# A change to a kernel

A Trainium2 kernel in raw Bass. Each change is traced through the code before it is run; then its result is given, and at the end why.

## The inputs

From the reference program:

~~~python
D_MODEL = 1024
BATCH = 1
SEQ = 512
DEPTH = 1
N_HEADS = 8
N_KV = 2
GQ = N_HEADS // N_KV
HD = 64
Q_WIDTH = N_HEADS * HD
KV_WIDTH = N_KV * HD
WINDOW = 128
BLK = 128
N_FGROUPS = 4
FG_DIM = 128
F_WIDTH = N_FGROUPS * FG_DIM
N_BUCKETS = 32
MAX_DIST = 128
D_FF = 2816
EPS = 1e-6
NEG = -1e30
IN_WIDTH = Q_WIDTH + 2 * KV_WIDTH + F_WIDTH + 2 * D_MODEL
kernel_name = "hybrid_window_gqa_fnet_gated_macaron"
_drawn_inputs = setup_inputs
def setup_inputs(seed: int = 0) -> dict:
    key = jax.random.key(seed)
    ks = jax.random.split(key, 20)
    f32 = jnp.float32
    def w(k, shape, fan_in):
        return jax.random.normal(k, shape, f32) * (fan_in ** -0.5)
    def gain(k, shape):
        return 1.0 + 0.02 * jax.random.normal(k, shape, f32)
    return {
        "x": jax.random.normal(ks[0], (BATCH, SEQ, D_MODEL), f32),
        "g_ffn1": gain(ks[1], (DEPTH, D_MODEL)),
        "w_up1": w(ks[2], (DEPTH, D_MODEL, 2 * D_FF), D_MODEL),
        "w_down1": w(ks[3], (DEPTH, D_FF, D_MODEL), D_FF),
        "g_mix": gain(ks[4], (DEPTH, D_MODEL)),
        "w_in": w(ks[5], (DEPTH, D_MODEL, IN_WIDTH), D_MODEL),
        "b_gate": 0.01 * jax.random.normal(ks[6], (DEPTH, 2 * D_MODEL), f32),
        "sink": 0.5 * jax.random.normal(ks[7], (DEPTH, N_HEADS), f32),
        "rel_bias": 0.5 * jax.random.normal(ks[8], (N_BUCKETS, N_HEADS), f32),
        "w_branch_a": w(ks[9], (DEPTH, Q_WIDTH, D_MODEL), Q_WIDTH),
        "w_branch_b": w(ks[10], (DEPTH, F_WIDTH, D_MODEL), F_WIDTH),
        "w_out": w(ks[11], (DEPTH, D_MODEL, D_MODEL), D_MODEL),
        "g_ffn2": gain(ks[12], (DEPTH, D_MODEL)),
        "w_up2": w(ks[13], (DEPTH, D_MODEL, 2 * D_FF), D_MODEL),
        "w_down2": w(ks[14], (DEPTH, D_FF, D_MODEL), D_FF),
        "g_final": gain(ks[15], (D_MODEL,)),
    }
def setup_inputs(seed=0):
    import zlib
    import numpy as np
    out = dict(_drawn_inputs(seed))
    spreads = {}
    factors = {'g_ffn1': 6.11,
     'g_mix': 7.208,
     'b_gate': 64.0,
     'sink': 8.0,
     'g_ffn2': 7.717,
     'g_final': 8.168}
    for name, (base, spread) in spreads.items():
        noise = np.random.default_rng([zlib.crc32(name.encode()), seed]).standard_normal(out[name].shape)
        drawn = base * np.exp(spread * noise) if base else spread * noise
        out[name] = __import__('jax').numpy.asarray(drawn.astype(out[name].dtype))
    for name, factor in factors.items():
        out[name] = (out[name] * factor).astype(out[name].dtype)
    return out
~~~

## The kernel

This version passes the check below. Parts that the changes do not touch are left out, as marked.

~~~python
from contextlib import ExitStack
import numpy as np
import concourse.bass as bass
from concourse import mybir
F32 = mybir.dt.float32
F32R = mybir.dt.float32r
ACT = mybir.ActivationFunctionType
ALU = mybir.AluOpType
P = 128
SEQ, D_MODEL, D_FF = 512, 1024, 2816
N_HEADS, N_KV, HD = 8, 2, 64
GQ = N_HEADS // N_KV
BLK = WINDOW = 128
N_BUCKETS, MAX_DIST = 32, 128
N_FGROUPS, FG_DIM = 4, 128
Q_WIDTH, KV_WIDTH, F_WIDTH = N_HEADS * HD, N_KV * HD, N_FGROUPS * FG_DIM
EPS, NEG = 1e-6, -1e30
DK = D_MODEL // P
FK = D_FF // P
TB = SEQ // P
SLOTS = 4
BANKS = 4
DOWN_TILES = [list(range(14, 20)), list(range(2, 8)), list(range(8, 14)), [0, 1, 20, 21]]
DOWN_PARTS = [len(tiles) for tiles in DOWN_TILES]
assert sorted(sum(DOWN_TILES, [])) == list(range(FK)) and len(DOWN_PARTS) == SLOTS
DIRECT = 4
VECTOR_SUMS = 2
PAIRS = FK - DIRECT
assert DIRECT % 2 == 0 and PAIRS % 2 == 0
UP_GRANULES = 2 * DIRECT + SLOTS * PAIRS
G_UP = [0, None]
G_DOWN = [UP_GRANULES, None]
G_F = G_DOWN[0] + SLOTS * DK
G_K = G_F + N_FGROUPS
G_V, G_Q = G_K + 1, G_K + 2
G_B = G_Q + GQ
G_A = G_B + 2 * DK
G_OUT = G_A + 2 * DK
G_UP[1] = G_OUT + DK
G_DOWN[1] = G_UP[1] + UP_GRANULES
G_WIN = [g + 2 * DIRECT for g in G_UP]
G_END = G_DOWN[1] + SLOTS * DK
O_UP = [0, None]
O_DOWN = [2 * DIRECT, None]
O_F = O_DOWN[0] + DK
O_K = O_F
O_V, O_Q = O_K + 1, O_K + 2
O_B = O_Q + GQ
O_A = O_B + 2 * DK
O_OUT = O_A + 2 * DK
# ... lines 51 to 53 left out
B_SUM, B_RSTD = [4, 0, 4, 4], [5, 1, 5]
B_F, B_POS, B_COS, B_SIN, B_VT = [4, 5, 6, 7], [4, 5], 6, 7, 3
B_S = 4
B_PT, B_O = [2, 6], 3
B_B = [0, 1, 7]
HALF = SEQ // 2
T_B11, T_2, T_B21, T_4, T_1, T_3, T_B22, T_B12 = range(8)
T_HI_ORDER = [T_B11, T_1, T_B21, T_2, T_4, T_3, T_B22]
T_LO_ORDER = [T_B11, T_2, T_B21, T_4, T_1, T_3, T_B22]
HK = DK // 2
G0, G1, G2, G3 = range(4)
W_X, W_Y = [4, 5], [6, 7]
CONV = [7, 8, 9, 1, 2, 3, 4, 5, 6, 0, 10]
NHALF = SEQ // 2
TP = TB // 2
CH_AT = 2 * TP * NHALF
TABLE = CH_AT + 2 * FG_DIM
C_ALL, S_ODD, S_EVEN = slice(P, P + NHALF + 2), slice(0, P), slice(P + NHALF + 1, 2 * NHALF)
FILL = 8
X_SCALAR = [("h", 0), ("w", 0), ("h", 1), ("c", 0), ("h", 2), ("h", 3), ("h", 4), ("h", 5), ("h", 6), ("h", 7),
            ("w", 1), ("s", 0), ("s", 1), ("s", 2), ("s", 3), ("w", 2), ("w", 3), ("w", 4), ("d", 0), ("w", 5)]
X_VECTOR = [("h", 0), ("w", 0), ("x", 0), ("h", 1), ("h", 2), ("h", 3), ("h", 4), ("h", 5), ("h", 6), ("h", 7),
            ("x", 6), ("w", 1), ("x", 1), ("x", 2), ("x", 3), ("x", 4), ("x", 5), ("x", 7), ("v", 0), ("w", 2),
            ("w", 3), ("w", 4), ("d", 0), ("w", 5)]
NREL = 2 * WINDOW + 1
ROWS = 4 * DK + 2 * DK
def t5_buckets():
    rel = np.arange(-WINDOW, WINDOW + 1)
    half = N_BUCKETS // 2
    max_exact = half // 2
    n = np.abs(rel)
    n_safe = np.maximum(n, 1).astype(np.float32)
    large = max_exact + (np.log(n_safe / max_exact) / np.log(MAX_DIST / max_exact)
                         * (half - max_exact)).astype(np.int32)
    large = np.minimum(large, half - 1)
    return (rel > 0).astype(np.int32) * half + np.where(n < max_exact, n, large)
# ... lines 90 to 103 left out
def window(nb):
    blocks = [TB - 1 - j for j in (nb + 1, nb, nb - 1) if 0 <= j < TB]
    return blocks, blocks[0] - (TB - 2 - nb)
MIXER_TENSOR = """
# ... lines 108 to 125 left out
MIXER_SCALAR = """
# ... lines 127 to 135 left out
MIXER_VECTOR = """
# ... lines 137 to 151 left out
def mixer_schedule(order):
    words = [step.split() for step in order.replace("\n", " ").split(";") if step.strip()]
    return [(kind, *map(int, numbers)) for kind, *numbers in words]
def granule_tiles(g):
    for down in G_DOWN:
        if down <= g < down + SLOTS * DK:
            return DOWN_PARTS[(g - down) % SLOTS]
    if G_B <= g < G_A and (g - G_B) % SLOTS >= 2 or G_A <= g < G_OUT and (g - G_A) % 2:
        return GQ
    return DK
def landed(g):
    return 16 * (g // SLOTS + 1 - PAIRS * sum(g >= down for down in G_DOWN))
def window_count(q, group):
    if group == G3:
        return SLOTS * (q + 1) - (q == PAIRS - 1)
    if group == G0:
        return SLOTS * q - 1 if q else 0
    return SLOTS * q + group
def turn_index(u, b):
    return sum(len(window(v // N_KV)[0]) for v in range(u)) + b
def build(nc, io):
# ... lines 173 to 179 left out
    bias_rows = nc.dram_tensor("bias_rows", [N_HEADS, SEQ], F32, kind="Internal").ap()
    with ExitStack() as ctx:
        base = 16512
        at = [base]
        TILE_AT = SEQ * 4
        def place(name, shape, dt, offset=None):
            here = at[0] if offset is None else offset
            size = int(np.prod(shape[1:])) * 4
            t = nc.alloc_sbuf_tensor_at(name, shape, dt, offset=here)
            if offset is None:
                at[0] = here + (size + 31) // 32 * 32
            return t, here, (size + 31) // 32 * 32
# ... lines 192 to 257 left out
        def reuse(name, shape, dt):
            t, where, size = place(name, shape, dt, here[0])
            here[0] += size
            assert here[0] <= act_end
            return t, where
# ... lines 263 to 283 left out
        banks = [ctx.enter_context(nc.psum_tensor(f"bank{i}", [P, SEQ], F32)) for i in range(8)]
        def sem(name):
            return ctx.enter_context(nc.semaphore(name))
# ... lines 287 to 296 left out
        w_hi_ready, h_hi_ready, sq_ready = sem("w_hi_ready"), sem("h_hi_ready"), sem("sq_ready")
# ... lines 298 to 317 left out
        mixed, m_lo_ready, scaled_dve = sem("mixed"), sem("m_lo_ready"), sem("scaled_dve")
        w_used, turned, bias_done = sem("w_used"), sem("turned"), sem("bias_done")
        gain_turned = sem("gain_turned")
        sum_done, rstd_done, v_turned = sem("sum_done"), sem("rstd_done"), sem("v_turned")
# ... lines 322 to 332 left out
        def tile(t, m):
            if isinstance(m, int):
                return t[:, m * SEQ:(m + 1) * SEQ]
            return t[:, bass.ds(m * SEQ, SEQ)]
        def h_of(n):
            return (h_hi, h_lo) if n == NORM_MIX else (hf_hi, hf_lo)
        def z_bank(r, p):
            return (O_DOWN[r] + p) % BANKS
        def pair_slot(r, group):
            return (G_WIN[r] + group) % SLOTS
        def halves(ap):
            return ap.rearrange("p (b t) -> p b t", b=2)
        def x_bank(m):
            return [2, 3, 4, 5, 6, 7, 1, 2][m]
        def uv_of(i):
            return uv_t[:, i, :] if i < 3 else ub_t[:, :]
        def group_of_four(t, slot, kk):
            return t[:, slot, N_FGROUPS * kk:N_FGROUPS * (kk + 1), :].rearrange("p f n -> p (f n)")
        def half_rows(v):
            return slice(v * HD, (v + 1) * HD)
        q_of = [qo_hi, qo_lo]
        def last_bank(h):
            return (O_DOWN[1] + DK - 1 + h) % BANKS
        def gain(n, m):
            if isinstance(m, int):
                return consts[:, n * DK + m:n * DK + m + 1]
            return consts[:, bass.ds(m + n * DK, 1)]
        @block.sync
        def _(sp):
            def load(g, dst, src, it=0, n=0):
                if g >= SLOTS or n:
                    sp.wait_ge(w_lo_ready, g - SLOTS + 1 + n * it)
                sp.dma_start(dst, src).then_inc(raw_landed[g % SLOTS], 16)
            def up(r, it, j, n=0):
                g = G_UP[r] + j
                col = it * (2 * P) + (j // 2) * P + (j % 2) * D_FF
                cols = slice(col, col + P) if isinstance(it, int) else bass.ds(sp.snap(col), P)
                load(g, raw[:, g % SLOTS, :, :], w_up[r][:, :, cols], it, n)
            def window_loads(r, q, it=0):
                if q == 1:
                    sp.wait_ge(w_lo_ready, G_WIN[r])
                elif q:
                    sp.wait_ge(w_lo_ready, G_WIN[r] + window_count(q - 2, G1) + 1 + 2 * SLOTS * it)
                for a, group, at_, row in ((0, G0, 0, 0), (0, G1, 0, HK), (1, G1, HK, HK), (1, G3, HK, 0)):
                    col = (DIRECT + q) * P + a * D_FF + 2 * P * it
                    cols = slice(col, col + P) if isinstance(it, int) else bass.ds(sp.snap(col), P)
                    sp.dma_start(pair_raw[q % 2][:, pair_slot(r, group), at_:at_ + HK, :],
                                 w_up[r][:, row:row + HK, cols]).then_inc(pair_landed[q % 2], 16)
            def down(r, m, j, n=0):
                g = G_DOWN[r] + j
                cols = slice(m * P, (m + 1) * P) if isinstance(m, int) else bass.ds(sp.snap(m * P), P)
                if j < SLOTS - 1:
                    k0, nk = DOWN_TILES[j][0], DOWN_PARTS[j]
                    load(g, raw[:, g % SLOTS, 0:nk, :], w_down[r][:, k0:k0 + nk, cols], m, n)
                else:
                    k0, k1 = DOWN_TILES[j][0], DOWN_TILES[j][2]
                    load(g, raw[:, g % SLOTS, 2:4, :], w_down[r][:, k1:k1 + 2, cols], m, n)
                    cols = slice(m * P, (m + 1) * P) if isinstance(m, int) else bass.ds(sp.snap(m * P), P)
                    sp.dma_start(raw[:, g % SLOTS, 0:2, :], w_down[r][:, k0:k0 + 2, cols]).then_inc(down_second, 16)
# ... lines 392 to 397 left out
            for r in range(2):
# ... lines 399 to 405 left out
                if r == 1:
                    sp.wait_ge(w_used, G_UP[1])
                window_loads(r, 0)
                window_loads(r, 1)
# ... lines 410 to 461 left out
        def _(act):
            def copy(dst, src, scale=1.0):
                return nc.scalar.activation(dst, src, ACT.Copy, scale=scale)
            def split_hi(g, it=0, n=0):
                s, static = g % SLOTS, isinstance(it, int)
                nk = granule_tiles(g + n * it if static else g)
                act.wait_ge(raw_landed[s], landed(g) + 4 * n * it)
                if static and G_Q <= g + n * it < G_Q + GQ:
                    act.wait_ge(q_second[g + n * it - G_Q], 16)
                full = g + n * it if static else g
                for r, at_down in enumerate(G_DOWN):
                    if at_down <= full < at_down + SLOTS * DK and g % SLOTS == SLOTS - 1:
                        turn_ = (full - at_down) // SLOTS + (0 if static else it * (n // SLOTS))
                        act.wait_ge(down_second, turn_ * 16 + (16 * (DK * r + 1)))
                at_a = g - G_A if not static or n == 0 else g + n * it - G_A
                if 0 <= at_a < 2 * DK and at_a % 2:
                    turn_ = at_a // SLOTS + (0 if static else it)
                    act.wait_ge(a_second[at_a % SLOTS // 2], 16 * turn_ + 16)
                if g >= SLOTS:
                    act.wait_ge(w_used, g - SLOTS + 1 + n * it)
                copy(w_hi[:, s, 0:nk, :], raw[:, s, 0:nk, :]).then_inc(w_hi_ready, 1)
            def square_free(n, m):
                if not isinstance(m, int) or m >= 3:
                    act.wait_ge(sum_added, m + ((DK - 1) * (n - 1) - 2))
            def residual(n, m, odd, first=False):
                if n < NORM_FINAL:
                    copy(tile(h_of(n)[0], m), tile(xT, m), scale=gain(n, m)).then_inc(h_hi_ready, 1)
                else:
                    copy(gate_t[odd][:, :], tile(xT, m), scale=gain(n, m)).then_inc(h_hi_ready, 1)
                square(tile(xT, m), odd, first)
            def square(src, odd, first):
                nc.scalar.activation(ssum[:, :] if first else sq[:, odd, :], src, ACT.Square).then_inc(sq_ready, 1)
# ... lines 494 to 504 left out
            def diagonal_hi(n):
                act.wait_ge(rinv_ready, n + 1)
                for t in range(TB):
                    last = copy(diag_hi[:, t * P:(t + 1) * P], ident[:, :], scale=rinv[:, t:t + 1])
                last.then_inc(diag_hi_ready, 1)
            def x_hi(m):
                act.wait_ge(turned, m + 1)
                copy(tile(hf_hi, m), banks[x_bank(m)][:, :], scale=gain(NORM_FFN1, m)).then_inc(h_hi_ready, 1)
            def constants():
                act.wait_ge(bias_done, 1)
                copy(consts[:, DK:ROWS], banks[1][:, 0:ROWS - DK]).then_inc(consts_ready, 1)
                act.wait_ge(fills_ready, 3)
                copy(bias_row[:, P - 1:P - 1 + NREL], banks[1][0:N_HEADS, ROWS:ROWS + NREL]).then_inc(row_ready, 1)
                act.wait_ge(consts_ready, 1)
            def x_square(t):
                if t == 0:
                    for c in range(4):
                        act.wait_ge(x_landed[c], 16)
                else:
                    act.wait_ge(rows_squared, t)
                nc.scalar.activation(sq[:, :, :].rearrange("p a b -> p (a b)"), x_rows[:, t, :], ACT.Square,
                                     accum_out=row_squares[:, t:t + 1]).then_inc(rows_squared, 1)
# ... lines 527 to 537 left out
            def direct_hi(r, j):
                split_hi(G_UP[r] + j)
            def silu(r, d):
                act.wait_ge(out_read, O_UP[r] + 2 * d + 1)
                nc.scalar.activation(gate_t[d % 2][:, :], gate_t[d % 2][:, :], ACT.Silu).then_inc(silu_ready, 1)
            def direct_pairs(r):
                if r == 1:
                    direct_hi(r, 4)
                    diagonal_hi(NORM_FFN2)
                    direct_hi(r, 5)
                silu(r, 0)
                direct_hi(r, 6)
                silu(r, 1)
                direct_hi(r, 7)
                t_rounded(r, T_B11)
                if r == 0:
                    act.wait_ge(row_ready, 1)
                    act.dma_start(bias_rows, bias_row[:, :]).then_inc(bias_stored, 16)
                t_rounded(r, T_1)
                t_rounded(r, T_B21)
                group_hi(r, 0, G0)
                t_rounded(r, T_2)
                silu(r, 2)
                group_hi(r, 0, G1)
                t_rounded(r, T_4)
                t_rounded(r, T_3)
                silu(r, 3)
                group_hi(r, 0, G2)
                t_rounded(r, T_B22)
            def t_rounded(r, t):
                act.wait_ge(normed, 2 * HK * r + (HK if t in (T_B11, T_1) else 2 * HK))
                if t in (T_1, T_2, T_4, T_3):
                    act.wait_ge(t_formed, 4 * r + 1 + [T_1, T_2, T_4, T_3].index(t))
                copy(t_hi[:, t, :, :], t_sum[:, t, :, :]).then_inc(t_hi_ready, 1)
            def group_hi(r, q, group, it=0):
                slot = pair_slot(r, group)
                nk = HK if group == G3 else DK
                if group == G0:
                    act.wait_ge(s2_ready, PAIRS * r + q + 1 + 2 * it)
                elif group == G1:
                    act.wait_ge(pair_landed[q % 2], 64 * (PAIRS // 2 * r + q // 2 + 1) + 64 * it)
                elif group == G2:
                    act.wait_ge(s13_ready, 2 * (PAIRS * r + q + 1) + 4 * it)
                else:
                    act.wait_ge(s4_ready, PAIRS * r + q + 1 + 2 * it)
                count = G_WIN[r] + window_count(q, group)
                act.wait_ge(w_used, count - SLOTS + 1 + (1 if q == 1 and group == G0 else 0) + 2 * SLOTS * it)
                copy(w_hi[:, slot, 0:nk, :], pair_raw[q % 2][:, slot, 0:nk, :]).then_inc(w_hi_ready, 1)
            def first_product(r, q, it=0):
                act.wait_ge(p1_done, PAIRS * r + q + 1 + 2 * it)
                if q >= 2:
                    act.wait_ge(u3_ready, PAIRS * r + q - 1 + 2 * it)
                copy(p1_t[:, q % 2, :], banks[W_X[q % 2]][:, 0:HALF]).then_inc(p1_ready, 1)
            def silu_c11(r, q, it=0):
                act.wait_ge(c11_done, PAIRS * r + q + 1 + 2 * it)
                if q == 0:
                    act.wait_ge(product_ready, DIRECT * (r + 1))
                if q >= 2:
                    act.wait_ge(win_ready, PAIRS * r + q - 1 + 2 * it)
                nc.scalar.activation(gate_t[q % 2][:, 0:HALF], banks[W_X[q % 2]][:, 0:HALF],
                                     ACT.Silu).then_inc(c11_read, 1)
            def silu_c12(r, q, it=0):
                act.wait_ge(c12_ready, PAIRS * r + q + 1 + 2 * it)
                nc.scalar.activation(gate_t[q % 2][:, HALF:SEQ], gate_t[q % 2][:, HALF:SEQ],
                                     ACT.Silu).then_inc(gates_ready, 1)
            def pair_frame(r, q, it=0):
                group_hi(r, q, G2, it) if q else None
                first_product(r, q, it)
                group_hi(r, q + 1, G0, it)
                if q:
                    silu_c12(r, q - 1, it)
                group_hi(r, q, G3, it)
                silu_c11(r, q, it)
                group_hi(r, q + 1, G1, it)
            def a_rounded(r, c):
                tiles = slice(2 * c * SEQ, (2 * c + 2) * SEQ)
                if c < 6:
                    act.wait_ge(w_used, G_WIN[r] + window_count(PAIRS - 1, [G0, G0, G1, G1, G2, G2][c]) + 1)
                elif c == 6:
                    act.wait_ge(w_used, G_DOWN[r] + 1)
                else:
                    act.wait_ge(w_lo_ready, G_WIN[r] + window_count(PAIRS - 2, G3) + 1)
                if 2 * c + 1 >= DIRECT:
                    act.wait_ge(win_ready, PAIRS * r + 2 * c + 2 - DIRECT)
                else:
                    act.wait_ge(product_ready, DIRECT * r + 2 * c + 2)
                copy(a_hi[:, tiles], a_t[:, tiles]).then_inc(a_hi_ready, 1)
            def last_pair(r):
                q, g = PAIRS - 1, G_DOWN[r]
                group_hi(r, q, G2)
                a_rounded(r, CONV[0])
                first_product(r, q)
                a_rounded(r, CONV[1])
                silu_c12(r, q - 1)
                group_hi(r, q, G3)
                split_hi(g)
                a_rounded(r, CONV[2])
                a_rounded(r, CONV[3])
                silu_c11(r, q)
                split_hi(g + 1)
                for i in (4, 5, 6):
                    a_rounded(r, CONV[i])
                split_hi(g + 2)
                for i in (7, 8, 9):
                    a_rounded(r, CONV[i])
                silu_c12(r, q)
                act.wait_ge(w_used, g + 1)
                split_hi(g + 3)
                a_rounded(r, CONV[10])
            def turned_rows(m, odd):
                act.wait_ge(y_turned, m + 1)
                dst = y_rows[:, :, m * P:(m + 1) * P] if isinstance(m, int) else y_rows[:, :, bass.ds(m * P, P)]
                copy(dst, banks[6 + odd][:, :].rearrange("p (t d) -> p t d", t=TB)).then_inc(y_rows_ready, 1)
            def ffn_down(r, it, first=False, last=False, n=2 * SLOTS):
                for j in range(2):
                    g, m = G_DOWN[r] + SLOTS * j, 2 * it + j
                    ahead = not (r == 1 and last and j == 1)
                    if ahead:
                        for i in range(3):
                            split_hi(g + SLOTS + i, it, n)
                    if r == 1 and not (first and j == 0):
                        turned_rows(m - 1, 1 - j)
                    if not ahead:
                        break
                    nrm = NORM_MIX if r == 0 else NORM_FINAL
                    square_free(nrm, m)
                    act.wait_ge(out_read, O_DOWN[r] + j + 1 + 2 * it)
                    residual(nrm, m, j, first and j == 0)
                    if ahead:
                        split_hi(g + SLOTS + 3, it, n)
            for r in range(2):
                direct_pairs(r)
                pair_frame(r, 0)
                with act.Fori(0, PAIRS // 2 - 1) as it:
                    pair_frame(r, 1, it)
                    pair_frame(r, 2, it)
                last_pair(r)
                if r == 0:
                    act.wait_ge(consts_ready, 1)
                ffn_down(r, 0, first=True)
                with act.Fori(1, DK // 2 - 1) as it:
# ... lines 679 to 778 left out
                def mix(pair, n=SLOTS):
                    for i in range(2):
                        m = 2 * pair + i
                        split_hi(G_A + 2 * i + SLOTS, pair, n)
                        act.wait_ge(out_read, O_A + 2 * i + 1 + n * pair)
                        b = 4 * DK
                        b_gate = consts[:, b + m:b + m + 1] if isinstance(m, int) else consts[:, bass.ds(m + b, 1)]
                        nc.scalar.activation(gate_t[i][:, :], gate_t[i][:, :], ACT.Sigmoid,
                                             bias=b_gate).then_inc(gate_ready, 1)
                        split_hi(G_A + 2 * i + 1 + SLOTS, pair, n)
                        act.wait_ge(mixed, m + 1)
                        copy(tile(m_hi, m), up_t[i][:, :]).then_inc(m_hi_ready, 1)
# ... lines 791 to 817 left out
        def _(dve):
            vec = nc.vector
            def split_lo(g, it=0, n=0):
                s = g % SLOTS
                nk = granule_tiles(g + n * it if isinstance(it, int) else g)
                dve.wait_ge(w_hi_ready, g + 1 + n * it)
                vec.tensor_tensor(w_lo[:, s, 0:nk, :], raw[:, s, 0:nk, :], w_hi[:, s, 0:nk, :].bitcast(F32),
                                  ALU.subtract).then_inc(w_lo_ready, 1)
            def lo(dst, full, hi):
                return vec.tensor_tensor(dst, full, hi.bitcast(F32), ALU.subtract)
            def new_h_lo(n, m):
                dve.wait_ge(h_hi_ready, m + (DK * n + 1))
                hi_t, lo_t = h_of(n)
                vec.scalar_tensor_tensor(out=tile(lo_t, m), in0=tile(xT, m), scalar=gain(n, m),
                                         in1=tile(hi_t, m).bitcast(F32), op0=ALU.mult,
                                         op1=ALU.subtract).then_inc(h_lo_ready, 1)
            def norm_factors(n):
                mean(n)
                diagonal(n)
                factors(n)
            def diagonal(n):
                dve.wait_ge(rinv_ready, n + 1)
                dve.wait_ge(diag_hi_ready, n + 1)
                for t in range(TB):
                    block = slice(t * P, (t + 1) * P)
                    last = vec.scalar_tensor_tensor(out=diag_lo[:, block], in0=ident[:, :], scalar=rinv[:, t:t + 1],
                                                    in1=diag_hi[:, block].bitcast(F32), op0=ALU.mult, op1=ALU.subtract)
                last.then_inc(diag_lo_ready, 1)
            def factors(n):
                dve.wait_ge(rstd_done, n + 1)
                vec.tensor_copy(rstd[:, :], banks[B_RSTD[n]][:, :]).then_inc(rstd_ready, 1)
                dve.wait_ge(rstd_ready, n + 1)
            def mean(n, blocks=(0, TB), nth=0):
                t0, t1 = blocks
                dve.wait_ge(sum_done, n + nth)
                vec.tensor_scalar(var[:, t0:t1], banks[B_SUM[n]][:, 2 * t0:2 * t1:2], 1.0 / D_MODEL, EPS, ALU.mult,
                                  ALU.add).then_inc(var_ready, 1)
# ... lines 855 to 874 left out
            def direct_lo(r, j):
                split_lo(G_UP[r] + j)
            def gate(r, d):
                dve.wait_ge(w_used, G_UP[r] + 2 * d + 1)
                vec.tensor_tensor(gate_t[d % 2][:, :], banks[(O_UP[r] + 2 * d) % BANKS][:, :], rstd[:, :],
                                  ALU.mult).then_inc(out_read, 1)
            def up(r, d):
                dve.wait_ge(w_used, G_UP[r] + 2 * d + 2)
                vec.tensor_tensor(up_t[d % 2][:, :], banks[(O_UP[r] + 2 * d + 1) % BANKS][:, :], rstd[:, :],
                                  ALU.mult).then_inc(out_read, 1)
            def swish(r, d):
                dve.wait_ge(out_read, O_UP[r] + 2 * d + 2)
                dve.wait_ge(silu_ready, DIRECT * r + d + 1)
                vec.tensor_tensor(tile(a_t, d), gate_t[d % 2][:, :], up_t[d % 2][:, :],
                                  ALU.mult).then_inc(product_ready, 1)
            def direct_pairs(r):
# ... lines 891 to 920 left out
                t_rest(r, T_B21)
                group_lo(r, 0, G0)
                gate(r, 3)
                t_rest(r, T_4)
                group_lo(r, 0, G1)
                t_rest(r, T_1)
                sums(r, 1)
                up(r, 3)
                group_lo(r, 0, G2)
                t_rest(r, T_3)
                u2(r, 0)
                group_lo(r, 1, G0)
                t_rest(r, T_B22)
                swish(r, 3)
            def normed_h(n, m):
                left, right = (T_B11, T_B12) if m < HK else (T_B21, T_B22)
                dst = t_sum[:, left:right + 1:right - left, m % HK, :]
                vec.scalar_tensor_tensor(out=dst, in0=halves(tile(xT, m)), scalar=gain(n, m), in1=halves(rstd[:, :]),
                                         op0=ALU.mult, op1=ALU.mult).then_inc(normed, 1)
            def t_difference(r, i):
                to, one, two = ((T_1, T_B12, T_B11), (T_2, T_B22, T_1), (T_4, T_B21, T_2), (T_3, T_B22, T_B12))[i]
                dve.wait_ge(normed, 2 * HK * r + (HK if to == T_1 else 2 * HK))
                if i in (1, 2):
                    dve.wait_ge(t_formed, 4 * r + i)
                vec.tensor_tensor(t_sum[:, to, :, :], t_sum[:, one, :, :], t_sum[:, two, :, :],
                                  ALU.subtract).then_inc(t_formed, 1)
            def t_rest(r, t):
                users = {T_B11: 1, T_1: 2, T_2: 3, T_B21: 3, T_4: 3, T_3: 4, T_B22: 4}
                dve.wait_ge(t_formed, 4 * r + users[t])
                dve.wait_ge(t_hi_ready, len(T_HI_ORDER) * r + T_HI_ORDER.index(t) + 1)
                lo(t_lo[:, t, :, :], t_sum[:, t, :, :], t_hi[:, t, :, :]).then_inc(t_lo_ready, 1)
            def sums(r, q, it=0):
                blk = pair_raw[q % 2]
                a11, a22 = blk[:, pair_slot(r, G0), 0:HK, :], blk[:, pair_slot(r, G1), HK:DK, :]
                a21, s13 = blk[:, pair_slot(r, G3), HK:DK, :], blk[:, pair_slot(r, G2), :, :]
                dve.wait_ge(pair_landed[q % 2], 64 * (PAIRS // 2 * r + q // 2 + 1) + 64 * it)
                vec.tensor_tensor(s13[:, HK:DK, :], a11, a21, ALU.subtract).then_inc(s13_ready, 1)
                vec.tensor_tensor(s13[:, 0:HK, :], a21, a22, ALU.add).then_inc(s13_ready, 1)
                if isinstance(it, int) and q < VECTOR_SUMS:
                    a12, s2 = blk[:, pair_slot(r, G1), 0:HK, :], blk[:, pair_slot(r, G0), HK:DK, :]
                    dve.wait_ge(s13_ready, 2 * (PAIRS * r + q) + 1)
                    vec.tensor_tensor(s2, a22, s13[:, HK:DK, :], ALU.subtract).then_inc(s2_ready, 1)
                    dve.wait_ge(s2_ready, PAIRS * r + q + 1)
                    vec.tensor_tensor(blk[:, pair_slot(r, G3), 0:HK, :], a12, s2, ALU.subtract).then_inc(s4_ready, 1)
            def group_lo(r, q, group, it=0):
                slot = pair_slot(r, group)
                nk = HK if group == G3 else DK
                if group == G1:
                    dve.wait_ge(s4_ready, PAIRS * r + q + 1 + 2 * it)
                dve.wait_ge(w_hi_ready, G_WIN[r] + window_count(q, group) + 1 + 2 * SLOTS * it)
                vec.tensor_tensor(w_lo[:, slot, 0:nk, :], pair_raw[q % 2][:, slot, 0:nk, :],
                                  w_hi[:, slot, 0:nk, :].bitcast(F32), ALU.subtract).then_inc(w_lo_ready, 1)
            def u2(r, q, it=0):
                dve.wait_ge(p1_ready, PAIRS * r + q + 1 + 2 * it)
                dve.wait_ge(w_used, G_WIN[r] + window_count(q, G0) + 1 + 2 * SLOTS * it)
                vec.tensor_tensor(u2_t[:, q % 2, :], banks[W_Y[q % 2]][:, 0:HALF], p1_t[:, q % 2, :],
                                  ALU.add).then_inc(u2_ready, 1)
            def c2(r, q, it=0):
                dve.wait_ge(w_used, G_WIN[r] + window_count(q, G2) + 1 + 2 * SLOTS * it)
                vec.tensor_tensor(u3_t[:, :], banks[W_Y[q % 2]][:, 0:HALF], p1_t[:, q % 2, :],
                                  ALU.add).then_inc(u3_ready, 1)
                dve.wait_ge(u3_ready, PAIRS * r + q + 1 + 2 * it)
                vec.tensor_tensor(halves(up_t[q % 2][:, :]), halves(banks[z_bank(r, q % 2)][:, :]),
                                  u3_t[:, :].unsqueeze(1).broadcast_to([P, 2, HALF]), ALU.add).then_inc(z_read, 1)
            def c12(r, q, it=0):
                dve.wait_ge(u2_ready, PAIRS * r + q + 1 + 2 * it)
                dve.wait_ge(w_used, G_WIN[r] + window_count(q, G3) + 1 + (q == PAIRS - 1) + 2 * SLOTS * it)
                vec.tensor_tensor(gate_t[q % 2][:, HALF:SEQ], banks[z_bank(r, q % 2)][:, HALF:SEQ], u2_t[:, q % 2, :],
                                  ALU.add).then_inc(c12_ready, 1)
            def swiglu(r, q, it=0):
                dve.wait_ge(z_read, PAIRS * r + q + 1 + 2 * it)
                dve.wait_ge(gates_ready, PAIRS * r + q + 1 + 2 * it)
                dve.wait_ge(c11_read, PAIRS * r + q + 1 + 2 * it)
                vec.tensor_tensor(tile(a_t, DIRECT + q + 2 * it), gate_t[q % 2][:, :], up_t[q % 2][:, :],
                                  ALU.mult).then_inc(win_ready, 1)
            def pair_frame(r, q, it=0):
                if q:
                    c2(r, q - 1, it)
                    sums(r, q + 1, it)
                    group_lo(r, q, G2, it)
                if q:
                    u2(r, q, it)
                    c12(r, q - 1, it)
                    group_lo(r, q + 1, G0, it)
                group_lo(r, q, G3, it)
                if q:
                    swiglu(r, q - 1, it)
                group_lo(r, q + 1, G1, it)
            def a_rest(r, i):
                tiles = slice(2 * CONV[i] * SEQ, (2 * CONV[i] + 2) * SEQ)
                dve.wait_ge(a_hi_ready, len(CONV) * r + i + 1)
                lo(a_lo[:, tiles], a_t[:, tiles], a_hi[:, tiles]).then_inc(a_lo_ready, 1)
            def last_pair(r):
                q, g = PAIRS - 1, G_DOWN[r]
                c2(r, q - 1)
                group_lo(r, q, G2)
                a_rest(r, 0)
                u2(r, q)
                a_rest(r, 1)
                c12(r, q - 1)
                group_lo(r, q, G3)
                swiglu(r, q - 1)
                split_lo(g)
                a_rest(r, 2)
                c2(r, q)
                a_rest(r, 3)
                split_lo(g + 1)
                for i in (4, 5, 6):
                    a_rest(r, i)
                split_lo(g + 2)
                a_rest(r, 7)
                a_rest(r, 8)
                c12(r, q)
                a_rest(r, 9)
                swiglu(r, q)
                split_lo(g + 3)
                a_rest(r, 10)
            def residual(n, m, o, scale, it=0, per=0):
                vec.scalar_tensor_tensor(out=tile(xT, m), in0=banks[o % BANKS][:, :], scalar=scale, in1=tile(xT, m),
                                         op0=ALU.mult, op1=ALU.add).then_inc(out_read, 1)
            def ffn_down(r, it, last=False, n=2 * SLOTS):
                nrm = NORM_MIX if r == 0 else NORM_FINAL
                for j in range(2):
                    g, o, m = G_DOWN[r] + SLOTS * j, O_DOWN[r] + j, 2 * it + j
                    ahead = not (r == 1 and last and j == 1)
                    if not ahead:
                        break
                    for i in range(3):
                        split_lo(g + SLOTS + i, it, n)
                    dve.wait_ge(w_used, g + SLOTS + n * it)
                    residual(nrm, m, o, 0.5)
                    if nrm < NORM_FINAL:
                        dve.wait_ge(out_read, o + 1 + 2 * it)
                        new_h_lo(nrm, m)
                    split_lo(g + SLOTS + 3, it, n)
            for r in range(2):
                direct_pairs(r)
                pair_frame(r, 0)
                with dve.Fori(0, PAIRS // 2 - 1) as it:
                    pair_frame(r, 1, it)
                    pair_frame(r, 2, it)
                last_pair(r)
                with dve.Fori(0, DK // 2 - 1) as it:
                    ffn_down(r, it)
                ffn_down(r, DK // 2 - 1, last=True)
                if r == 1:
                    break
                for step in mixer_schedule(MIXER_VECTOR):
                    kind = step[0]
                    if kind == "f":
                        grp = step[1]
                        if grp == N_FGROUPS - 1:
                            for t in range(TP):
                                if t == 0:
                                    dve.wait_ge(f_done, 3)
                                else:
                                    dve.wait_ge(w_used, G_F + N_FGROUPS)
                                dve.wait_ge(f_copied, t + 1)
                                for i, op in ((t, ALU.subtract), (TP + t, ALU.add)):
                                    vec.scalar_tensor_tensor(out=uv_of(i), in0=banks[B_F[TP + t]][:, :],
                                                             scalar=rinv[:, TP + t:TP + t + 1], in1=gate_t[t][:, :],
                                                             op0=ALU.mult, op1=op).then_inc(uv_formed, 1)
                            for nth, i in enumerate((0, 2, 1, 3)):
# ... lines 1084 to 1091 left out
                    elif kind == "k":
                        dve.wait_ge(w_used, G_K + 1)
                        vec.tensor_tensor(ga_t[:, ::-1], banks[O_K % BANKS][:, :], rstd[:, :], ALU.mult).then_inc(out_read, 1)
                    elif kind == "k_rest":
# ... lines 1096 to 1100 left out
                    elif kind == "v":
                        dve.wait_ge(w_used, G_V + 1)
                        vec.tensor_tensor(ua_t[:, ::-1], banks[O_V % BANKS][:, :], rstd[:, :], ALU.mult).then_inc(out_read, 1)
                    elif kind == "split":
                        split_lo(G_K + SLOTS + step[1])
                    elif kind == "q_read":
                        c = step[1]
                        dve.wait_ge(w_used, G_Q + c + 1)
                        vec.scalar_tensor_tensor(out=gate_t[(c + 1) % 2][:, :], in0=banks[(O_Q + c) % BANKS][:, :],
                                                 scalar=HD ** -0.5, in1=rstd[:, :], op0=ALU.mult,
# ... lines 1111 to 1193 left out
                    elif kind == "gate_b":
                        pair, i = step[1:]
                        n = SLOTS * pair + i
                        dve.wait_ge(w_used, G_B + n + 1)
                        if pair:
                            dve.wait_ge(out_read, O_B + n - 1)
                        vec.tensor_tensor(gate_t[i][:, :], banks[B_B[n % 3]][:, :], rstd[:, :], ALU.mult).then_inc(out_read, 1)
                    elif kind == "take_b":
                        pair, i = step[1:]
                        dve.wait_ge(w_used, G_B + SLOTS * pair + 2 + i + 1)
                        dve.wait_ge(gate_ready, 2 * pair + i + 1)
                        bank = banks[B_B[(SLOTS * pair + 2 + i) % 3]]
                        vec.tensor_tensor(tile(mix_b, 2 * pair + i), bank[:, :], gate_t[i][:, :],
                                          ALU.mult).then_inc(out_read, 1)
                def mix(pair, n=SLOTS):
                    for i in range(2):
                        m, g, o = 2 * pair + i, G_A + 2 * i, O_A + 2 * i
                        split_lo(g + SLOTS, pair, n)
                        dve.wait_ge(out_read, o - 1 + n * pair)
                        dve.wait_ge(w_used, g + 1 + n * pair)
                        vec.tensor_tensor(gate_t[i][:, :], banks[o % BANKS][:, :], rstd[:, :], ALU.mult).then_inc(out_read, 1)
                        dve.wait_ge(gate_ready, m + (DK + 1))
                        dve.wait_ge(w_used, g + 2 + n * pair)
                        vec.tensor_tensor(up_t[i][:, :], banks[(o + 1) % BANKS][:, :], gate_t[i][:, :],
                                          ALU.mult).then_inc(out_read, 1)
# ... lines 1219 to 1226 left out
                for m in range(DK):
                    dve.wait_ge(w_used, G_OUT + m + 1)
                    residual(NORM_FFN2, m, O_OUT + m, 1.0)
                    dve.wait_ge(out_read, O_OUT + m + 1)
# ... lines 1231 to 1248 left out
        def _(pool):
# ... lines 1250 to 1257 left out
            for n in range(4):
# ... lines 1259 to 1268 left out
                if n in (NORM_FFN1, NORM_FFN2):
                    r = 0 if n == NORM_FFN1 else 1
                    for q in range(VECTOR_SUMS, PAIRS):
                        blk = pair_raw[q % 2]
                        a12, a22 = blk[:, pair_slot(r, G1), 0:HK, :], blk[:, pair_slot(r, G1), HK:DK, :]
                        s2, s3 = blk[:, pair_slot(r, G0), HK:DK, :], blk[:, pair_slot(r, G2), HK:DK, :]
                        pool.wait_ge(s13_ready, 2 * (PAIRS * r + q) + 1)
                        nc.gpsimd.tensor_tensor(s2, a22, s3, ALU.subtract).then_inc(s2_ready, 1)
                        pool.wait_ge(s2_ready, PAIRS * r + q + 1)
                        nc.gpsimd.tensor_tensor(blk[:, pair_slot(r, G3), 0:HK, :], a12, s2,
                                                ALU.subtract).then_inc(s4_ready, 1)
        @block.tensor
        def _(pe):
            def passes(out_ap, pairs, lo_ready=None, first=True, last=True):
                for i, (w, x_) in enumerate(pairs):
                    nc.tensor.matmul(out_ap, w[0], x_[0], start=first and i == 0, stop=False)
                    nc.tensor.matmul(out_ap, w[0], x_[1], start=False, stop=False)
                if lo_ready is not None:
                    pe.wait_ge(*lo_ready)
                for i, (w, x_) in enumerate(pairs):
                    mm = nc.tensor.matmul(out_ap, w[1], x_[0], start=False, stop=last and i == len(pairs) - 1)
                return mm
            def granule(g, out_ap, x_parts, first=True, last=True, it=0, n=0, tiles=None, x_ready_at=None, done=True,
# ... lines 1292 to 1313 left out
                if done:
                    mm.then_inc(w_used, 1)
                return mm
            def h_parts(k):
                return tile(h_hi, k), tile(h_lo, k)
            def hf_parts(k):
                return tile(hf_hi, k), tile(hf_lo, k)
            def h_ready(n):
                def wait(k):
                    pe.wait_ge(h_hi_ready, DK * n + k + 1)
                    pe.wait_ge(h_lo_ready, DK * n + k + 1)
                return wait
            def sum_squares(n):
                pe.wait_ge(sum_added, (DK - 1) * n)
                for t in range(TB):
                    mm = nc.tensor.matmul(banks[B_SUM[n]][:, 2 * t:2 * t + 2], ssum[:, t * P:(t + 1) * P], ones_r[:, 0:2].bitcast(F32),
                                          start=True, stop=True)
                mm.then_inc(sum_done, 1)
            def spread_factors(n):
                pe.wait_ge(diag_hi_ready, n + 1)
                nc.tensor.matmul(banks[B_RSTD[n]][:, :], ones_r[:, :], diag_hi[:, :], start=True, stop=False)
                pe.wait_ge(diag_lo_ready, n + 1)
                nc.tensor.matmul(banks[B_RSTD[n]][:, :], ones_r[:, :], diag_lo[:, :], start=False, stop=True).then_inc(rstd_done, 1)
            def x_tile(m):
                if m % 2 == 0:
                    pe.wait_ge(x_landed[m // 2], 16)
                if m == DK - 2:
                    pe.wait_ge(row_ready, 1)
                if m == DK - 1:
                    pe.wait_ge(x_ready, 1)
                for t in range(TB):
                    mm = nc.tensor.transpose(banks[x_bank(m)][:, t * P:(t + 1) * P],
                                             x_rows[:, t, m * P:(m + 1) * P], ident[:, :])
                mm.then_inc(turned, 1)
            def warm_up(count):
                for _ in range(count):
                    nc.tensor.matmul(banks[1][:, SEQ - P:SEQ], ones_r[:, :].bitcast(F32), ones_r[:, :].bitcast(F32), start=True, stop=True)
            pe.wait_ge(fills_ready, 1)
# ... lines 1352 to 1355 left out
            def ffn_first(tiles):
                last = tiles[-1] == DK - 1
                granule(G_UP[0], banks[O_UP[0] % BANKS][:, :], hf_parts, first=tiles[0] == 0, last=last, tiles=tiles,
                        done=last, by_tile=True, x_ready_at=h_ready(NORM_FFN1))
            def ffn_up(r, it, first=False, n=SLOTS):
                nrm = NORM_FFN1 if r == 0 else NORM_FFN2
                for j in range(SLOTS):
# ... lines 1363 to 1375 left out
                    if first and r == 1 and j == 1:
                        spread_factors(nrm)
            def product(r, q, it, group, at_, t, out_ap, first=True):
                slot, hi, lo_ = pair_slot(r, group), t_hi[:, t, :, :], t_lo[:, t, :, :]
                ready = G_WIN[r] + window_count(q, group) + 1 + 2 * SLOTS * it
                pe.wait_ge(w_hi_ready, ready)
                if q <= 1 and isinstance(it, int):
# ... lines 1383 to 1393 left out
            def last_product(r, q, it=0):
                pe.wait_ge(z_read, PAIRS * r + q + 1 + 2 * it)
                product(r, q, it, G3, 0, T_B22, banks[z_bank(r, q % 2)][:, HALF:SEQ], first=False).then_inc(w_used, 1)
            def pair_frame(r, q, it=0):
                p = q % 2
                x_ap, y_ap, z = banks[W_X[p]][:, 0:HALF], banks[W_Y[p]][:, 0:HALF], banks[z_bank(r, p)]
                if q >= 2:
                    pe.wait_ge(c11_read, PAIRS * r + q - 1 + 2 * it)
                product(r, q, it, G0, 0, T_B11, x_ap).then_inc(p1_done, 1)
                if q >= 2:
                    pe.wait_ge(u3_ready, PAIRS * r + q - 1 + 2 * it)
                product(r, q, it, G0, HK, T_2, y_ap).then_inc(w_used, 1)
                if q:
                    last_product(r, q - 1, it)
                pe.wait_ge(p1_ready, PAIRS * r + q + 1 + 2 * it)
                product(r, q, it, G1, 0, T_B21, x_ap, first=False).then_inc(c11_done, 1)
                if q >= 2:
                    pe.wait_ge(c12_ready, PAIRS * r + q - 1 + 2 * it)
                elif q == 0:
                    pe.wait_ge(out_read, O_DOWN[r] - 2)
                product(r, q, it, G1, HK, T_4, z[:, 0:HALF]).then_inc(w_used, 1)
                product(r, q, it, G2, 0, T_1, z[:, HALF:SEQ])
                pe.wait_ge(u2_ready, PAIRS * r + q + 1 + 2 * it)
                product(r, q, it, G2, HK, T_3, y_ap, first=False).then_inc(w_used, 1)
            def a_parts(tiles):
                return lambda k: (tile(a_hi, tiles[k]), tile(a_lo, tiles[k]))
            def turn_rows(m, odd):
                pe.wait_ge(h_hi_ready, m + (DK * NORM_FINAL + 1))
                if not isinstance(m, int) or m >= 2:
                    pe.wait_ge(y_rows_ready, m - 1)
                for t in range(TB):
                    mm = nc.tensor.transpose(banks[6 + odd][:, t * P:(t + 1) * P],
                                             gate_t[odd][:, t * P:(t + 1) * P], ident[:, :])
                mm.then_inc(y_turned, 1)
# ... lines 1428 to 1439 left out
                        def a_ready(k, tiles=DOWN_TILES[j]):
                            if k % 2 == 0:
                                need = len(CONV) * r + 1 + CONV.index(tiles[k] // 2)
                                pe.wait_ge(a_hi_ready, need)
                                pe.wait_ge(a_lo_ready, need)
# ... lines 1445 to 1462 left out
            for r in range(2):
# ... lines 1464 to 1477 left out
                def f_rows(j):
                    g = G_F + j
                    slot = g % SLOTS
                    def rows_of(t, k, i):
                        return t[:, k * SEQ + i * P:k * SEQ + (i + 1) * P]
# ... lines 1483 to 1491 left out
                    for t in range(TB):
# ... lines 1493 to 1495 left out
                        if j == N_FGROUPS - 1 and t < TB - 1:
                            mm.then_inc(f_done, 1)
                    mm.then_inc(w_used, 1)
                for step in mixer_schedule(MIXER_TENSOR):
                    kind = step[0]
# ... lines 1501 to 1529 left out
                        def of_sines(t):
                            return t.rearrange("p (b n) -> p b n", n=P)[:, 0:TB:TB - 1, :]
                        def of_cosines(t):
                            return t[:, C_ALL]
# ... lines 1534 to 1629 left out
                def mixed_ready(k):
                    if k == 0 or k == DK - 1:
                        need = DK - 1 if k == 0 else DK
                        pe.wait_ge(m_hi_ready, need)
                        pe.wait_ge(m_lo_ready, need)
# ... lines 1635 to 1660 left out
                    def parts(k, tiles=DOWN_TILES[j]):
                        cols = slice(tiles[k] * SEQ + h * HALF, tiles[k] * SEQ + (h + 1) * HALF)
                        return a_hi[:, cols], a_lo[:, cols]
# ... lines 1664 to 1672 left out
INPUTS = ["x", "g_ffn1", "w_up1", "w_down1", "g_mix", "w_in", "b_gate", "sink", "rel_bias", "w_branch_a",
          "w_branch_b", "w_out", "g_ffn2", "w_up2", "w_down2", "g_final"]
def kernel(**inputs):
# ... lines 1676 to 1681 left out
    for name, a in host.items():
        arrays[f"in_{name}_dram"] = a
        io[name] = nc.dram_tensor(f"in_{name}_dram", a.shape, mybir.dt.from_np(a.dtype), kind="ExternalInput").ap()
    io["out"] = nc.dram_tensor("out_dram", (1, SEQ, D_MODEL), F32, kind="ExternalOutput").ap()
# ... lines 1686 to 1689 left out
~~~

## The check

Each version is built for the chip and then run in the instruction-level simulator with its race detector on. The run must end, and the outputs must be finite and agree with the reference within bounds. A version can fail by a data race, a semaphore race, a deadlock, NaN or inf, wrong values, a read of memory that it has not written, or a refusal by the build. The simulator fills memory that was never written with NaN and refuses most reads of bytes that still belong to an earlier tile. The race detector takes semaphore waits and drains, with what follows from them, as order. Queue order serves between TensorE's matmuls and transposes, except in the row-tile case below; on another engine it does not order a compute instruction's write after an earlier compute instruction's read, whatever the distance. It also counts as data races, when nothing orders them, two engines on one PSUM bank and 32-partition quadrant, reads included; two matmuls from different row tiles of one tiling mode into one bank and quadrant; and two Pool instructions in which different Q7 cores both read or both write the same 16 partitions, the cores being counted from each operand's start partition. A wait on an engine's compute instruction covers its earlier compute instructions. Most reads of SBUF or PSUM bytes last written under another tensor's name are refused, padding included.

## Change 1, to the kernel above

~~~diff
--- before.py
+++ after.py
@@ -581,7 +581,7 @@
                 else:
                     act.wait_ge(s4_ready, PAIRS * r + q + 1 + 2 * it)
                 count = G_WIN[r] + window_count(q, group)
-                act.wait_ge(w_used, count - SLOTS + 1 + (1 if q == 1 and group == G0 else 0) + 2 * SLOTS * it)
+                act.wait_ge(w_used, count - SLOTS + 1 + (1 if (q, group) in ((1, G0), (PAIRS - 1, G3)) else 0) + 2 * SLOTS * it)
                 copy(w_hi[:, slot, 0:nk, :], pair_raw[q % 2][:, slot, 0:nk, :]).then_inc(w_hi_ready, 1)
             def first_product(r, q, it=0):
                 act.wait_ge(p1_done, PAIRS * r + q + 1 + 2 * it)
@@ -628,8 +628,8 @@
                 a_rounded(r, CONV[0])
                 first_product(r, q)
                 a_rounded(r, CONV[1])
+                group_hi(r, q, G3)
                 silu_c12(r, q - 1)
-                group_hi(r, q, G3)
                 split_hi(g)
                 a_rounded(r, CONV[2])
                 a_rounded(r, CONV[3])
@@ -996,16 +996,15 @@
             def pair_frame(r, q, it=0):
                 if q:
                     c2(r, q - 1, it)
+                    group_lo(r, q, G1, it)
                     sums(r, q + 1, it)
                     group_lo(r, q, G2, it)
-                if q:
                     u2(r, q, it)
                     c12(r, q - 1, it)
                     group_lo(r, q + 1, G0, it)
                 group_lo(r, q, G3, it)
                 if q:
                     swiglu(r, q - 1, it)
-                group_lo(r, q + 1, G1, it)
             def a_rest(r, i):
                 tiles = slice(2 * CONV[i] * SEQ, (2 * CONV[i] + 2) * SEQ)
                 dve.wait_ge(a_hi_ready, len(CONV) * r + i + 1)
@@ -1013,6 +1012,7 @@
             def last_pair(r):
                 q, g = PAIRS - 1, G_DOWN[r]
                 c2(r, q - 1)
+                group_lo(r, q, G1)
                 group_lo(r, q, G2)
                 a_rest(r, 0)
                 u2(r, q)
@@ -1029,12 +1029,12 @@
                     a_rest(r, i)
                 split_lo(g + 2)
                 a_rest(r, 7)
+                c12(r, q)
                 a_rest(r, 8)
-                c12(r, q)
+                swiglu(r, q)
                 a_rest(r, 9)
-                swiglu(r, q)
+                a_rest(r, 10)
                 split_lo(g + 3)
-                a_rest(r, 10)
             def residual(n, m, o, scale, it=0, per=0):
                 vec.scalar_tensor_tensor(out=tile(xT, m), in0=banks[o % BANKS][:, :], scalar=scale, in1=tile(xT, m),
                                          op0=ALU.mult, op1=ALU.add).then_inc(out_read, 1)
~~~

### Trace

1. The hunks in order.
 - `group_hi` in ACT: the extra one on the `w_used` wait now also applies to `(PAIRS - 1, G3)`.
 - ACT `last_pair`: `group_hi(r, q, G3)` goes before `silu_c12(r, q - 1)`.
 - DVE `pair_frame`: `group_lo` of G1 leaves the end of frame q-1 and enters frame q, between `c2(q-1)` and `sums(q+1)`; the two `if q` merge.
 - DVE `last_pair`: adds `group_lo(r, q, G1)` after `c2`.
 - DVE `last_pair` tail: `c12(q)` precedes `a_rest(8)`, `swiglu(q)` precedes `a_rest(9)`, `a_rest(10)` precedes `split_lo(g + 3)`. It touches z bank, `gate_t`, `a_t`, `a_lo`, `w_lo`.

2. Is any G1 granule lost or doubled? PAIRS = 18. G1 of pair 0 is in `direct_pairs`. The loop runs it = 0..7, frames 1 and 2, so pairs 1..16; `last_pair` does 17. Frame 0 used to do pair 1 and now does none. Each occurs once.

3. Does the order of `w_lo_ready` still match `window_count`? Indices are G0(q) = 4q-1, G3(q-1) = 4q, G1(q) = 4q+1, G2(q) = 4q+2. DVE emits G0(1), G3(0), then in frame 1 G1(1), G2(1), G0(2), G3(1), then G1(2). Last: G3(16) at 68, G1(17) at 69, G2(17) at 70. Identical order. With `it`, the wait is `4q+1+1+8*it` for q = 1, 2, so a middle trip it = 3, q = 2 gives 34, which is pair 8: 4*8+2. It agrees.

4. Can the later G1 starve a load that `sums(q+1)` needs? SP's load of pair q+1 waits for `window_count(q-1, G1) + 1`, and G1(q-1) is now in frame q-1, ahead of `sums(q+1)` in frame q. For pair 17 it is G1(15), in frame 15. `s4_ready` for q ≥ 2 comes from `sums(q)`, in frame q-1, and Pool; for q = 1 it comes from `sums(1)` in `direct_pairs`, on DVE. No cycle there.

5. Does `c2(q-1)` need G1(q)? It waits for `w_used` of G2(q-1), which PE issues in frame q-1 from u2(q-1), G1(q-1) and G2(q-1), all earlier on DVE. It needs nothing of G1(q). PE's `last_product(q-1)` needs `z_read` from that c2 and G3(q-1).

6. G1's waits used to stand before c2; did c2 lean on them? `u3_t` was last read by c2(q-2). The `w_used` wait for G2(q-1) follows PE's use of w_lo G2(q-1), issued after that read, so it is covered. The write to `up_t` follows `dve.wait_ge(u3_ready, ...)`, and a wait on an engine's compute instruction covers its earlier compute instructions, swish(2) or swiglu(q-3) included. `sums(q+1)` overwrites slot G2 last read by group_lo(q-1, G2); c2's `w_used` wait covers it.
 - Reloading pair_raw[q%2]: SP waits for G1(q)'s w_lo, and that instruction waited for `s4_ready`, so Pool's reads are finished too.
 - `w_lo` slot G1: w_hi of G1(q) waited for `w_used` 4(q-1)+2, which covers G1(q-1).

7. Can `s4_ready` be met by another increment? For q = 1 the wait is 2 + 18r, before `sums(2)` is issued, so Pool cannot yet add. Pool's q = 2 waits for a later s13 of DVE, which covers DVE's s4(1). No semaphore race.

8. Moved `group_hi(17, G3)`: is w_hi slot G3 free? count is G_WIN+71; count-4+1 = 68 covers only indices to 67. G3(16) is index 68. Formerly silu_c12(16) supplied that through c12. The new extra one gives 69, exactly G3(16). In-loop calls with q = 1, 2 or 3 are unaffected. The DVE w_lo write follows that w_hi increment. Waiting for 69 needs c2(16) and p1(17)'s earlier work, none needing silu_c12(16), so it closes without deadlock.

9. Tail: c12(17) waits for `w_used` 73 = G_DOWN+1. Does that need a_rest(8)? PE's exact placement is left out. However, ACT's `a_rounded` for c = 6, which is CONV[8], itself waits for G_DOWN+1, and a_rest(8) needs that result; so 73 must arrive without a_rest(8). swiglu(17) needs silu_c12(17), which ACT reaches after roundings 7, 8, 9; these wait on `w_used`, products and win counts that exist, never on `a_lo_ready`. No cycle.

10. a_rest(10) needs a_hi 11, after split_hi(g+3). That waits for the load (SP: w_lo_ready ≥ g, met by G3(17)), `down_second` and w_used g+1. Neither needs w_lo of g+3. a_rounded(10) needs win_ready 18, from swiglu(17), now earlier. The `a_lo` overlay lines are left out; a_rest(10)'s a_hi wait is unchanged, and the skipped split_lo reads live `raw` and `w_hi`.

11. Banks: c12(17) reads z bank O_DOWN+1, while down m = 0 uses bank O_DOWN%4. The Trainium skill's PSUM page treats different banks as free of collision. Operand kinds do not change.

12. Forecast: no fault found. The riskiest access is the early w_hi write of G3(17), closed by the added one in its `w_used` wait; the residual doubt is the left-out PE tail and overlays.

Verdict before the run: it passes the check (chance of passing: 88 in 100).

### Result

The version passed the check.

## Why change 1 passed

A near version failed with a data race:

~~~text
RaceCondition: Single-core race (core 0)
WRITE(w_hi_70) without proper synchronization with prior op READ(w_hi_70) which is PE instruction #1685, but this WRITE is only synchronized with PE instructions through #1683.
Prior Instruction I-4280 :  PE Matmult out=[dt.float32@bank0_set+256:[[512, 128], [1, 256]]] in=[dt.float32r@t_lo_68_set+6144:[[7168, 128], [1, 256]], dt.float32r@w_hi_70_set+3072:[[4096, 128], [1, 128]]] start_tensor_calc=False stop_tensor_calc=False tile_size=(128, 128) tile_position=(0, 0) 
[cut]
~~~

From that version to this one:

~~~diff
--- before.py
+++ after.py
@@ -582,5 +582,5 @@
                     act.wait_ge(s4_ready, PAIRS * r + q + 1 + 2 * it)
                 count = G_WIN[r] + window_count(q, group)
-                act.wait_ge(w_used, count - SLOTS + 1 + (1 if q == 1 and group == G0 else 0) + 2 * SLOTS * it)
+                act.wait_ge(w_used, count - SLOTS + 1 + (1 if (q, group) in ((1, G0), (PAIRS - 1, G3)) else 0) + 2 * SLOTS * it)
                 copy(w_hi[:, slot, 0:nk, :], pair_raw[q % 2][:, slot, 0:nk, :]).then_inc(w_hi_ready, 1)
             def first_product(r, q, it=0):
~~~

The delicate spot is `w_hi` slot G3 of the last pair. Change 1 puts `group_hi(r, q, G3)` before `silu_c12(r, q - 1)`. That silu's wait on `c12_ready` had implied, through `c12`, that PE had finished G3 of pair 16, whose `w_used` value is G_WIN + 69. The plain wait for G3 of pair 17 is (G_WIN + 71) - 4 + 1 = G_WIN + 68, one granule short, because the last pair's G3 has its own place in the order (71 instead of 72). The term `(PAIRS - 1, G3)` raises it to G_WIN + 69.

The near version lacks only that term. Its message names a write of `w_hi_70` against a PE read at offset 3072 with `t_lo_68` at 6144, writing bank 0 from column 256. With slots of 1024 elements that is slot 3; 6144 / 1024 is `T_B22`; and bank 0 with the upper half is `z_bank(0, 0)`. This is `last_product` of an even pair, likely pair 16 at r = 0. The write is ordered only through PE #1683, while the read is #1685.

The deciding rule comes from the check and the message: ACT's write needs a wait that covers PE's earlier read. The chip itself is not run.

The trace in hindsight. The forecast was right. Step 8 decided it: 68 covers indices to 67, G3(16) is index 68, and the added one gives 69. The near version's message confirms that this term is needed. Step 9 partly leaned on left-out PE code, but the wait of `a_rounded` for c = 6 on `G_DOWN[r] + 1` supports it. Step 10 left the `a_lo` overlay open and step 12 the PE tail; the pass settles both for the simulator.

To carry over. When a write into a reused slot moves ahead of an instruction whose wait implied the slot was free, recount the write's own wait against the index of the slot's last reader, above all at the last trip where the numbering is irregular.
